# A change to a kernel

A Trainium2 kernel in Tile. Each change is traced through the code before it is run; then its result is given, and at the end why.

## The inputs

From the reference program:

~~~python
D_MODEL = 1024
BATCH = 1
SEQ = 1024
DEPTH = 1
CHUNK = 64
N_ATTN_HEADS = 8
HEAD_DIM = 64
ATTN_WIDTH = N_ATTN_HEADS * HEAD_DIM
CONV_GROUPS = 8
CONV_WIDTH_CH = 512
CONV_K = 3
Q_BLOCK = 128
FFN_HIDDEN = int(math.ceil(8 * D_MODEL / 3 / 256) * 256)
RMS_EPS = 1e-6
_COLS = [ATTN_WIDTH, ATTN_WIDTH, ATTN_WIDTH, N_ATTN_HEADS,
         CONV_WIDTH_CH, CONV_WIDTH_CH, CONV_WIDTH_CH,
         D_MODEL, D_MODEL]
IN_COLS = sum(_COLS)
_SPLITS = list(np.cumsum(_COLS)[:-1])
kernel_name = "hybrid_shortconv_fox_sandwich_block"
_drawn_inputs = setup_inputs
def setup_inputs(seed: int = 0) -> dict:
    key = jax.random.key(seed)
    ks = jax.random.split(key, 12)
    f32 = jnp.float32
    def nrm(k, shape, fan_in):
        return jax.random.normal(k, shape, f32) * (fan_in ** -0.5)
    def gain(k):
        return 1.0 + 0.05 * jax.random.normal(k, (DEPTH, D_MODEL), f32)
    return {
        "x": jax.random.normal(ks[0], (BATCH, SEQ, D_MODEL), f32),
        "norm_mix_pre": gain(ks[1]),
        "norm_mix_post": gain(ks[2]),
        "w_in": nrm(ks[3], (DEPTH, D_MODEL, IN_COLS), D_MODEL),
        "b_f": 2.0 + 0.5 * jax.random.normal(ks[4], (DEPTH, N_ATTN_HEADS), f32),
        "conv_w": nrm(ks[5], (DEPTH, CONV_K, CONV_WIDTH_CH), CONV_K),
        "w_branch": nrm(ks[6], (DEPTH, 2, ATTN_WIDTH, D_MODEL), ATTN_WIDTH),
        "w_out": nrm(ks[7], (DEPTH, D_MODEL, D_MODEL), D_MODEL),
        "norm_ffn_pre": gain(ks[8]),
        "norm_ffn_post": gain(ks[9]),
        "w_gate_up": nrm(ks[10], (DEPTH, D_MODEL, 2 * FFN_HIDDEN), D_MODEL),
        "w_down": nrm(ks[11], (DEPTH, FFN_HIDDEN, D_MODEL), FFN_HIDDEN),
    }
def setup_inputs(seed=0):
    import zlib
    import numpy as np
    out = dict(_drawn_inputs(seed))
    spreads = {}
    factors = {}
    for name, (base, spread) in spreads.items():
        noise = np.random.default_rng([zlib.crc32(name.encode()), seed]).standard_normal(out[name].shape)
        drawn = base * np.exp(spread * noise) if base else spread * noise
        out[name] = __import__('jax').numpy.asarray(drawn.astype(out[name].dtype))
    for name, factor in factors.items():
        out[name] = (out[name] * factor).astype(out[name].dtype)
    return out
~~~

## The kernel

This version passes the check below. Parts that the changes do not touch are left out, as marked.

~~~python
from collections import defaultdict, deque
from contextlib import ExitStack
from types import SimpleNamespace
import concourse.bass as bass
import concourse.tile as tile
from concourse import mybir
from concourse.masks import make_identity, make_upper_triangular
from concourse._compat import with_exitstack
F32 = mybir.dt.float32
F32R = mybir.dt.float32r
AF = mybir.ActivationFunctionType
ALU = mybir.AluOpType
PSUM = bass.MemoryType.PSUM
DRAM = bass.MemoryType.DRAM
P = 128
S = 1024
D = 1024
KT = D // P
ST = S // P
NC = 512
# ... lines 21 to 23 left out
FH = 2816
NF = FH // P
# ... lines 26 to 35 left out
NPRE = 11
B11, B21, B22, T1, T2, T3, T4 = range(7)
A11, A12, A22, S2, S3, S4, S1 = range(7)
# ... lines 39 to 55 left out
):
    n1, n2 = slice(0, NC), slice(NC, S)
    engines = ("tensor", "vector", "scalar", "gpsimd", "sync")
    strict = [()]
    class InOrder:
        def __init__(self, name):
            self.name, self.engine = name, getattr(bass_nc, name)
# ... lines 63 to 79 left out
    def pool(name, bufs=1, side="left", space=None):
        kw = dict(name=name, bufs=bufs)
        if space is not DRAM:
            kw["reuse_waits"] = "tile"
        if space is not None:
            kw["space"] = space
        else:
            kw["side"] = side
        stack = ExitStack()
        ctx.callback(stack.close)
        return stack.enter_context(tc.tile_pool(**kw)), stack.close
    def f32(ap):
        return ap.bitcast(F32)
    def add(o, a, b):
        nc.vector.tensor_tensor(o, a, b, op=ALU.add)
    def sub(o, a, b):
        nc.vector.tensor_tensor(o, a, b, op=ALU.subtract)
    def mul(o, a, b):
        nc.vector.tensor_tensor(o, a, b, op=ALU.mult)
    def pinned(call, *names):
        was, strict[0] = strict[0], names
        call()
        strict[0] = was
    def ahead(call, by=80):
        with tc.high_priority(offset=by):
            call()
    def copy(o, a):
        nc.scalar.activation(o, a, AF.Copy)
    def split(hi, lo, src):
        copy(hi, src)
        sub(lo, src, f32(hi))
    def mm3(ps, a, b, start, stop, **kw):
        ah, al = a
        bh, bl = b
        nc.tensor.matmul(ps, ah, bh, start=start, stop=False, **kw)
        nc.tensor.matmul(ps, ah, bl, start=False, stop=False, **kw)
        nc.tensor.matmul(ps, al, bh, start=False, stop=stop, **kw)
    cpool, _ = pool("const")
    stat, _ = pool("stat", 4, side="right")
    stat.tile([P, 56], F32, name="pad", bufs=1)
    dpool, _ = pool("dram", space=DRAM)
# ... lines 121 to 125 left out
    a_dram = {
# ... lines 127 to 129 left out
    pre_dram = [dpool.tile([2, P, NC], F32, name=f"pre_dram{f}") for f in range(NPRE)]
# ... lines 131 to 144 left out
    def bcast_row(row, p, by=None, **kw):
# ... lines 146 to 150 left out
    def rms_scale(ssq, rest=None, tile_=st_tile, w=1):
        return rms_finish(*rms_root(ssq, rest, tile_, w), tile_, w)
    def rms_root(ssq, rest=None, tile_=st_tile, w=1):
# ... lines 154 to 161 left out
    def rms_finish(va, sq, tile_=st_tile, w=1):
        r0 = tile_("r0", w)
        nc.vector.reciprocal(r0, sq)
        t0, r1 = (tile_(n, w) for n in ("t0", "r1"))
# ... lines 166 to 170 left out
        nc.vector.scalar_tensor_tensor(r1, t0, 1.5, r0, op0=ALU.add, op1=ALU.mult)
        return r1
    zp, z_close = pool("z", side="right")
    def z_tile(name, dt=F32, w=S):
        return zp.tile([P, S], dt, tag="z", name=name, bufs=2)[:, :w]
    h_pool, h_close = pool("h1", side="right")
    def h_pair(name, shape):
        return [h_pool.tile(shape, F32R, name=f"{name}{t}") for t in "hl"]
# ... lines 179 to 187 left out
    ah, ah_close = pool("ah")
# ... lines 189 to 203 left out
    strict[0] = engines
    ap.tile([P, D], F32, tag="hn", name="room", bufs=2)
    xq = deque([load_x(0)])
    for _ in range(4):
# ... lines 208 to 219 left out
    xq.append(load_x(2))
# ... lines 221 to 226 left out
    for _ in range(33):
        nc.tensor.transpose(spin[:, 0, :], ident, ident)
    def split_wv(k, halves="hl"):
        wr = wrs[k].rearrange("p (n c) -> p n c", n=2)
        if "h" in halves:
            copy(wvh[:, k], wr)
        if "l" in halves:
            sub(wvl[:, k], wr, f32(wvh[:, k]))
    def norm_sum(st):
        xt = xq.popleft()
# ... lines 237 to 240 left out
    def norm_rest(st, xt, hn, rs):
        for c in (n1, n2) if st < 2 else (slice(0, D),):
# ... lines 243 to 245 left out
        if st + 3 < ST:
            xq.append(load_x(st + 3))
# ... lines 248 to 251 left out
    hraw = ah.tile([P, KT, NC], F32, name="hraw")
# ... lines 253 to 258 left out
    def upper(st, tps):
        ss = slice(st * P, (st + 1) * P)
        ops = [tuple(t[:, :, ss] for t in b) for b in (hB11, hB21)]
        def rest():
            for q in range(2):
                copy(hraw[:, 4 * q : 4 * q + 4, ss], tps[q])
        return ops, rest
    def turn(st, hn):
        sl = st % 4
        ss = slice(sl * P, (sl + 1) * P)
        tps = [turned(hn, q) for q in range(2)]
        if st < 4:
            ops, rest = upper(st, tps)
            for op, tp in zip(ops, tps):
                split(*op, tp)
            return ops, rest
        b12, b12h, b12l = (
            vf_tile(dt=dt)[:, :NC].rearrange("p (a b) -> p a b", b=P) for dt in (F32, F32R, F32R)
        )
        split(b12h, b12l, tps[0])
        bot = [t[:, :, ss] for t in hB22]
        split(*bot, tps[1])
        copy(b12, tps[0])
        def rest():
            t12, t34 = (
                z_tile(n).rearrange("p (t k s) -> p t k s", t=2, k=4) for n in ("t12", "t34")
            )
            sub(t12[:, 0], b12, hraw[:, 0:4, ss])
            sub(t12[:, 1], tps[1], t12[:, 0])
            sub(t34[:, 0], tps[1], b12)
            sub(t34[:, 1], hraw[:, 4:8, ss], t12[:, 1])
            split(*(t[:, :, :, ss] for t in hT12), t12)
            split(*(t[:, :, :, ss] for t in hT34), t34)
        return [(b12h, b12l), bot], rest
    def w0_tiles():
        return [
            w0.tile([P, KT, P], dt, tag=n, name=n, bufs=1)
            for n, dt in (("r0", F32), ("h0", F32R), ("l0", F32R))
        ]
    PASSES = dict(hh=(0, wvh), lh=(1, wvh), hl=(0, wvl))
    def v_bank():
        return psa.tile([P, 2, NC], F32, tag="pv", name="pv", bufs=2)
    def v_mm(pv, ops, k, which, start=False, stop=False):
        half, w = PASSES[which]
        for n in range(2):
            nc.tensor.matmul(
                pv[:, n, :HV], ops[k // 4][half][:, k % 4, :], w[:, k, n, :],
                start=start, stop=stop,
            )
    def v_out(st, pv):
        vs = av.tile([P, VF + 8], F32, tag="vs", name="vs", bufs=2)[:, :VF]
        copy(vs.rearrange("p (n c) -> p n c", n=2), pv[:, :, :HV])
        nc.gpsimd.dma_start(v_dram[st * P : (st + 1) * P, :], vs[:, :AW])
        return lambda: add(ff[:, st, :], vs[:, AW:VF], bf)
    def v_tile(st, ops, first=None):
        pv = v_bank()
        for k in range(KT):
            src = ops[k // 4]
            for n in range(2):
                mm3(
# ... lines 319 to 324 left out
        if first is not None:
            first()
        v_out(st, pv)()
    def high(op, tp):
        copy(op[0], tp)
    def low(op, tp):
        sub(op[1], tp, f32(op[0]))
    def norm_halves():
        xt = xq.popleft()
        hn = ap.tile([P, D], F32, tag="hn", name="hn", bufs=2)
        sa, sb, rest, neg = (st_tile(n) for n in ("ssq", "nm", "nm", "nm"))
        nc.scalar.activation(hn[:, n1], xt[:, n1], AF.Square, accum_out=sa)
        nc.vector.tensor_tensor_reduce(
            hn[:, n2], xt[:, n2], xt[:, n2], 1.0, 0.0, op0=ALU.mult, op1=ALU.add,
            accum_out=sb,
        )
        nc.vector.tensor_scalar(rest, sb, 1.0 / D, EPS, op0=ALU.mult, op1=ALU.add)
        nc.vector.tensor_scalar(neg, sb, -0.5 / D, -0.5 * EPS, op0=ALU.mult, op1=ALU.add)
        return xt, hn, rms_scale(sa, (rest, neg))
# ... lines 344 to 367 left out
    for k in range(2):
        v0(k, "hh", start=k == 0)
    v0(0, "hl")
    for k in range(2):
        v0(k, "lh")
    v0(1, "hl")
    for k in (2, 3):
        v0(k, "hh")
        v0(k, "lh")
    v0(4, "hh")
    tp1 = [turned(hn1, q) for q in range(2)]
    v0(4, "lh")
    for k in (5, 6, 7):
        for which in ("hh", "lh"):
            v0(k, which)
    v0(2, "hl")
    op1, rest1 = upper(1, tp1)
    for k in (3, 4):
        split_wv(k, "l")
        v0(k, "hl")
# ... lines 388 to 397 left out
    for which in ("hh", "lh", "hl"):
        for k in range(4):
            v1(k, which, start=which == "hh" and k == 0)
    v0(5, "hl")
    for which in ("hh", "lh"):
# ... lines 403 to 405 left out
    hn = norm(2)
    three = norm_sum(3)
    three = norm_rest(3, *three[:2], rms_scale(three[2]))
    cur = turn(2, hn)
    for k in (6, 7):
        v0(k, "hl", stop=k == 7)
    ff0 = v_out(0, pv0)
    rest1()
    for k in range(4, KT):
        v1(k, "hl", stop=k == 7)
    hn = three
    ff1 = v_out(1, pv1)
    ff0()
    ff1()
    sub(mask, tri, ident)
    nc.vector.tensor_scalar(mask, mask, BIG, None, op0=ALU.mult)
    strict[0] = ("vector", "scalar")
    for st in range(2, ST):
        ops, rest = cur
        if st < 4:
            rest()
        if st + 1 < ST:
            cur = turn(st + 1, hn)
        if st + 2 < ST:
            hn = norm(st + 2)
        if st == 3:
            pinned(
                lambda: nc.sync.dma_start(cw, conv_w[0].rearrange("t (c p) -> p t c", p=P)),
                "sync",
            )
        if st + 3 == ST:
            ax_close()
            w0, w0_close = pool("w0", side="right")
            r0, h0, l0 = w0_tiles()
            nc.sync.dma_start(r0, win[:, C_Q : C_Q + P].rearrange("(k p) m -> p k m", p=P))
            split(h0, l0, r0)
        if st + 1 == ST:
            strict[0] = ("vector", "scalar")
        v_tile(st, ops, rest if st + 1 == ST else None)
        if 4 <= st < ST - 1:
            rest()
        if st > 2:
            strict[0] = ()
    ah_close()
    av_close()
    ap_close()
    psa_close()
    wpool, _ = pool("w")
    def flat(t):
        return t.rearrange("p a b -> p (a b)")
    def kblk(t):
        return t.rearrange("p (a b) -> p a b", b=P)
    def wtile(tag, bufs, dt=F32, shape=(P, KT, P)):
        return wpool.tile(list(shape), dt, tag=tag, name=tag, bufs=bufs)
    def raw_t():
        return wtile("raw", 3)
    def hi_t():
        return wtile("hi", 4, F32R)
    def lo_t():
        return wtile("lo", 3, F32R)
    def s4_t():
        return wtile("s4", 1, F32, (P, 4, P))
    def s4h_t():
        return wtile("s4h", 2, F32R, (P, 4, P))
    def s4l_t():
        return wtile("s4l", 2, F32R, (P, 4, P))
    def kmaj(src):
        return src.rearrange("(k p) m -> p k m", p=P)
    LO, UP = slice(0, 4), slice(4, 8)
    def prep_first(src1, there=None):
        if there is None:
            r1 = raw_t()
            nc.sync.dma_start(r1, kmaj(src1))
            h1, l1 = hi_t(), lo_t()
            split(h1, l1, r1)
# ... lines 481 to 487 stand in the diff
        sx = wtile("sx", 1)
        s2, s3 = sx[:, LO], sx[:, UP]
        (pinned if behind else lambda call, _: call())(lambda: sub(s3, a11, a21), "vector")
        s1 = a21
        add(s1, a21, a22)
        sub(s2, s1, a11)
        hx, lx = hi_t(), lo_t()
# ... lines 495 to 509 stand in the diff
    def prep_rest_alone(src1, src2):
        r1 = raw_t()
        nc.sync.dma_start(r1, kmaj(src1))
        return prep_rest(src2, r1, True)
    def bank(psp, name):
        return psp.tile([P, NC], F32, tag="mm", name=name)
    def prod(ps, w, b, first):
        (ah, al), (bh, bl) = w, b
        kw = {} if first else dict(skip_group_check=True)
        for k in range(4):
            mm3(
                ps,
                (ah[:, k, :], al[:, k, :]),
                (bh[:, k, :], bl[:, k, :]),
                first and k == 0,
                k == 3,
                **kw,
            )
    def t_(tmp, name):
        return tmp.tile([P, NC], F32, tag=name, name=name)
    def strassen_firsts(ws, hb, psp, tmp):
        b1s = [bank(psp, "b1") for _ in ws]
        p1s = [t_(tmp, "c21") for _ in ws]
        for w, b1, p1 in zip(ws, b1s, p1s):
            prod(b1, w["A11"], hb[B11], True)
            copy(p1, b1)
        for w, b1 in zip(ws, b1s):
            prod(b1, w["A12"], hb[B21], False)
        return list(zip(b1s, p1s))
    def strassen(w, hb, psp, tmp, p1=None, mid=None):
        b1 = None
        if p1 is None:
            b1 = bank(psp, "b1")
            prod(b1, w["A11"], hb[B11], True)
            p1 = t_(tmp, "c21")
            copy(p1, b1)
        b2, b3 = bank(psp, "b2"), bank(psp, "b3")
        prod(b2, w["S2"], hb[T2], True)
        c12 = t_(tmp, "c12")
        add(c12, p1, b2)
        prod(b3, w["S1"], hb[T1], True)
        c22 = t_(tmp, "c22")
        add(c22, p1, b3)
        if b1 is not None:
            prod(b1, w["A12"], hb[B21], False)
        prod(b2, w["S3"], hb[T3], False)
        add(c22, c22, b2)
        if mid is not None:
            mid()
        prod(b3, w["S4"], hb[B22], False)
        add(c12, c12, b3)
        prod(b2, w["A22"], hb[T4], False)
        c21 = p1
        add(c21, p1, b2)
        return b1, c12, c21, c22
    class Pairs:
        def __init__(self, srcs, prep=None):
            self.srcs = deque(srcs)
            self.q = deque()
            self.prep = prep or prep_pair
        def more(self):
            if self.srcs and len(self.q) < 2:
                self.q.append(self.prep(*self.srcs.popleft()))
        def get(self, more=True):
            while more and len(self.q) < 2 and self.srcs:
                self.more()
            return self.q.popleft()
    t0_, t0_close = pool("att0")
    pp, pp_close = pool("p", 2)
    pst, pst_close = pool("pst", space=PSUM)
    psm, psm_close = pool("psm", 6, space=PSUM)
    def wcols(c0):
        return win[:, c0 : c0 + P]
    jobs = [("qk", j, C_Q + j * P, C_K + j * P) for j in range(4)]
    for m in (0, 2):
        for i in (m, m + 1):
            jobs.append(("z", i, C_GC + i * P, C_HC + i * P))
        jobs.append(("gb", m, C_GB + m * P, C_GB + (m + 1) * P))
    jobs += [("gate", d, C_GATE_C + d * P, C_GATE_A + d * P) for d in range(8)]
    pairs = Pairs([(wcols(a), wcols(b)) for _, _, a, b in jobs[2:]])
    def forget_sums():
        tmp = s4_t().rearrange("p a b -> p (a b)").rearrange("p (n s h) -> n p s h", n=8, s=ST)
# ... lines 592 to 604 left out
        sub(d1, ea, d1)
        ru = ft("ru")
        nc.vector.reciprocal(ru, u1)
        mul(d1, d1, ru)
# ... lines 609 to 616 left out
    def forget_store(logf, pre):
        cps = bank(psm, "cps")[:, : ST * H].rearrange("p (s h) -> p s h", s=ST)
# ... lines 619 to 621 left out
        copy(cs_, cps.rearrange("p s h -> p h s"))
        return cs_
    def forget_turn(cs_):
        ctp = bank(psm, "ctp")[:, :P]
        nc.tensor.transpose(ctp[: H * ST, :], cs_.rearrange("p h s -> p (h s)"), ident)
        cT = t0_.tile([H * ST, P], F32, tag="cT", name="cT")
        copy(cT, ctp[: H * ST, :])
# ... lines 629 to 637 left out
    def k_load(j):
        kl = flat(lo_t()) if j % 2 else z_tile("kl", F32R)
        nc.sync.dma_start(f32(kl), qk_dram[j][1])
        qks[j] = [None, kl]
    def q_load(j):
        qks[j][0] = flat(raw_t()) if j else z_tile("q0")
        nc.sync.dma_start(qks[j][0], qk_dram[j][0])
    def qk_tiles(j):
        stacks[j] = flat(hi_t()), flat(lo_t()), flat(hi_t()), qks[j][1]
    def split_q(j, c):
        qq, (qh, ql, _, _) = qks[j][0], stacks[j]
# ... lines 649 to 652 left out
    def split_k(j, c):
        _, _, kh, kl = stacks[j]
        copy(kh[:, c], f32(kl[:, c]))
        if c.stop == S:
            return lambda: sub(kl, f32(kl), f32(kh))
    def load_v(j):
        if j:
            t = t1.tile([P, ST, P], F32, tag="v", name="v", bufs=2)
        else:
            t = z_tile("v0").rearrange("p (s c) -> p s c", c=P)
# ... lines 663 to 666 left out
    def qk(j, i):
# ... lines 668 to 670 left out
        sps = [pss.tile([P, 2, NC], F32, tag="S", name="sp", bufs=2) for _ in range(1 + wide)]
        parts = [(0, n // 2), (n // 2, n)] if wide else [(0, n)]
        qi = slice(i * P, (i + 1) * P)
        for b, (k0, k1) in enumerate(parts):
            for x, (q_, k_) in enumerate(((qh, kh), (qh, kl), (ql, kh))):
                for e in range(2):
                    r = slice(e * HD, (e + 1) * HD)
# ... lines 678 to 695 left out
    def p_tile(t, e):
        if (t, e) not in ps_:
            if t == 1:
                ps_[t, e] = flat(wtile("sx", 1) if e else raw_t())
# ... lines 700 to 730 left out
    def turn_bank(t, e, half, engine, at_=None):
# ... lines 732 to 735 left out
        if (t, e) not in ptTs:
            ptTs[t, e] = (
                t1.tile([P, ST, P], F32, tag="pT", name="ptT", bufs=6)
                if t
                else raw_t()
            )
        if at_ is None:
# ... lines 743 to 750 left out
        def drain():
            if engine == "ACT":
                copy(o, a)
# ... lines 754 to 766 left out
    def last_pair(w):
        ma, mb = (pst.tile([P, NC], F32, tag=t, name=t) for t in ("ma", "mb"))
        def pr(ps, a, b, first):
            prod(ps, w[a], h1b[b], first)
        c21, c12, c22, c11 = (t_(pp, n) for n in ("c21", "c12", "c22", "so"))
# ... lines 772 to 815 left out
        for slot, (row, half) in enumerate(((k, 1), (k, 0), (4 + k, 0), (4 + k, 1))):
# ... lines 817 to 835 left out
    def wb_load(n):
# ... lines 837 to 849 left out
        first = (A12, A11, S2, S4)[c]
# ... lines 851 to 875 left out
    for hh, hl in (hT12, hT34):
        h1b += [(hh[:, b], hl[:, b]) for b in range(2)]
    for ij, (kind, j, _, _) in enumerate(jobs):
# ... lines 879 to 888 left out
        if ij < 2:
            if ij == 0:
                r1 = raw_t()
                nc.sync.dma_start(r1, kmaj(wcols(jobs[1][2])))
                t0_.tile([P, S], F32, tag="p", name="room", bufs=2)
                h1, l1 = (
                    kblk(t0_.tile([P, S], F32R, tag="cb", name=n, bufs=2)) for n in ("h1", "l1")
# ... lines 896 to 907 left out
            _, c12, c21, c22 = strassen(w, h1b, psm, pp, p1, mid)
        elif ij < len(jobs) - 1:
# ... lines 910 to 916 left out
            c11, c12, c21, c22 = strassen(w, h1b, psm, pp, None, mid)
        else:
# ... lines 919 to 922 left out
            c11, c12, c21, c22 = last_pair(w)
# ... lines 924 to 963 left out
        for _, store in work:
# ... lines 965 to 973 left out
    um = um_pool.tile([P, KT, S], F32, name="um")
# ... lines 975 to 979 left out
            tp_.tile([P, 4, NC], F32R, tag=f"y{t}{n}", name=f"y{t}{n}", bufs=1) for t in "hl"
# ... lines 981 to 983 left out
        return tp_.tile([P, NC], F32, tag="sg", name="sg", bufs=4)
    t1, t1_close = pool("att1")
    strict[0] = engines
# ... lines 987 to 1000 left out
    was, sgs = {}, {}
# ... lines 1002 to 1007 left out
        for n, ns in enumerate((n1, n2)):
# ... lines 1009 to 1014 left out
    def branch_a(d, n, psp, tag):
        ns = (n1, n2)[n]
        ps = psp.tile([P, NC], F32, tag=tag, name="pba")
# ... lines 1018 to 1033 left out
    def inverse_rows(j, psp, tag, bufs=1):
        tr = psp.tile([P, 4, P], F32, tag=tag, name="tr", bufs=bufs)[: 2 * ST, 0, :]
        nc.tensor.transpose(tr, invs[j], ident)
        def drain():
# ... lines 1038 to 1043 left out
            rb = rbs[j] = tp_.tile([P, S], F32, tag="rb", name="rb", bufs=1)
# ... lines 1045 to 1071 left out
    def divide(j, n):
        ns = (n1, n2)[n]
# ... lines 1074 to 1087 left out
            h, l = (wtile("raw", 3, F32R) for _ in range(2))
# ... lines 1089 to 1092 left out
        for hl, t in enumerate((h, l)):
# ... lines 1094 to 1098 left out
        tb[B11] = tuple(khalf(wtile("raw", 3, F32R)) for _ in range(2))
# ... lines 1100 to 1103 left out
        tb[T1] = khalf(wtile("raw", 3, F32R)), khalf(wtile("sx", 1, F32R))
# ... lines 1105 to 1110 left out
    cuts, at = defaultdict(list), defaultdict(list)
# ... lines 1112 to 1217 left out
    psm, psm_close = pool("psm2", 8, space=PSUM)
# ... lines 1219 to 1231 left out
    PAIRS = ST // 2
    firsts, s3 = [None] * PAIRS, [None] * PAIRS
# ... lines 1234 to 1251 left out
    def sums(i, t):
        a11, a12, a21, a22 = blocks(i)
        s3[i] = t
# ... lines 1255 to 1260 left out
    p_s = [
        x for _ in range(2) for x in kept_halves(t0_.tile([P, S], F32, tag="cb", name="p_s", bufs=2))
    ]
    v_s, u_s = ([temps[:, 4 * i + u, :] for u in range(4)] for i in range(2))
    def gate(d, ns, sg=None):
        sg = sg_tile() if sg is None else sg
# ... lines 1267 to 1269 left out
        (wh, wl), (bh, bl) = wb[o], tb[b]
# ... lines 1271 to 1282 left out
    for _ in range(5):
# ... lines 1284 to 1311 left out
    strict[0] = ("tensor", "sync")
# ... lines 1313 to 1318 left out
        for _ in range(2)
# ... lines 1320 to 1329 left out
        x for t in (wtile("raw", 3), wtile("sx", 1)) for x in kept_halves(flat(t))
    ]
    late = {u: [gate(2 * u + 1 - x, n2, late.pop(0)) for x in range(2)] for u in (3, 0)}
    strict[0] = ("tensor", "sync", "vector", "scalar")
# ... lines 1334 to 1349 left out
    for u in range(4):
        load_wo(B21, u)
    for u in range(4):
        prod_b(pbanks[u], A22, u, T4, False)
        copy(v_s[u], pbanks[u])
        prod_b(vbanks[u], A12, u, B21, False)
        copy(u_s[u], vbanks[u])
        for x, t in enumerate((v_s[u], u_s[u])):
            sg = late[u][x]
            merge(2 * u + 1 - x, n2, sg, t, sg)
        if u == 0:
            first_ops(0, [s4h_t(), s4h_t()], [s4l_t(), s4l_t()])
            sums(0, s4_t())
            first_ops(1, hi_t(), lo_t())
    strict[0] = ("sync",)
    for n, o in ((3, T1), (2, T2)):
# ... lines 1366 to 1368 left out
    strict[0] = ()
# ... lines 1370 to 1373 left out
    psm, psm_close = pool("psm3", 4, space=PSUM)
    wy, wy_close = pool("wy", side="right")
    fe, fe_close = pool("fe", 2)
    ep, ep_close = pool("e")
    for n, o in ((4, T3), (5, T4)):
# ... lines 1379 to 1381 left out
    for o in (T3, T4):
# ... lines 1383 to 1385 left out
    def st2(name, bufs=2):
# ... lines 1387 to 1393 left out
    strict[0] = ("vector",)
    for i in range(2, PAIRS):
        first_ops(i, hi_t(), lo_t())
    for i in range(1, PAIRS):
        sums(i, ep.tile([P, 4, P], F32, name="s3") if i == 3 else sx[:, 4 * i - 4 : 4 * i])
    strict[0] = ()
    def load_xt(st):
        xt = ep.tile([P, D], F32, name="xt") if st % 3 == 2 else z_tile("xt")
# ... lines 1402 to 1405 left out
    qas, qbs = ([st2(n, PAIRS) for _ in range(PAIRS)] for n in ("qa", "qb"))
    wob = [t and both(t) for t in wo]
    b1s, b3s, c22s = {}, {}, {}
    def first(i):
        b1s[i] = pk.tile([P, NC], F32, tag="p1", name="p1")
        prod(b1s[i], firsts[i]["A11"], wob[B11], True)
        t = raw_t() if i < 3 else ep.tile([P, KT, P], F32, name="keep")
        keeps.append(flat(t))
        copy(keeps[i][:, n2], b1s[i])
    def second(i):
        q = bank(psm, "q")
        prod(q, firsts[i]["A12"], wob[B21], True)
        add(keeps[i][:, n1], keeps[i][:, n2], q)
        square(keeps[i][:, n1], qas[i][:, 0:1])
    def rest_ops(i):
        a = slice(2 * i * P, (2 * i + 1) * P)
        b = slice((2 * i + 1) * P, (2 * i + 2) * P)
        hx, lx = hi_t(), lo_t()
        split(hx[:, LO], lx[:, LO], um[:, LO, a])
        h1, l1 = hi_t(), lo_t()
        split(h1, l1, um[:, :, b])
        split(hx[:, UP], lx[:, UP], s3[i])
        h4, l4 = s4h_t(), s4l_t()
        split(h4, l4, um[:, UP, a])
        return dict(
            S2=(hx[:, LO], lx[:, LO]), S3=(hx[:, UP], lx[:, UP]),
            S1=(h1[:, LO], l1[:, LO]), A22=(h1[:, UP], l1[:, UP]),
            S4=(h4, l4),
        )
    def p_s2(i):
        prod(b1s[i], rests[i]["S2"], wob[T2], False)
        copy(keeps[i][:, n2], b1s[i])
    def p_s1(i):
        b3s[i] = bank(psm, "b3")
        prod(b3s[i], rests[i]["S1"], wob[T1], True)
    def p_s3(i):
        prod(b1s[i], rests[i]["S3"], wob[T3], False)
        c22s[i] = t_(fe, "c22")
        def keep():
            copy(c22s[i], b1s[i])
            add(c22s[i], c22s[i], b3s[i])
        ahead(keep)
        square(c22s[i], qbs[i][:, 1:2])
    def p_s4(i):
        prod(b3s[i], rests[i]["S4"], wob[B22], False)
        add(keeps[i][:, n2], keeps[i][:, n2], b3s[i])
        square(keeps[i][:, n2], qbs[i][:, 0:1])
    def p_a22(i):
        prod(b1s[i], rests[i]["A22"], wob[T4], False)
        square(b1s[i], qas[i][:, 1:2])
    def e_norm(i):
# ... lines 1457 to 1460 left out
        xp = [xts.popleft() for _ in range(2)]
        ssq = st2("ssq")
        for e, parts in enumerate(
            (((slice(0, D), keeps[i]),), ((n1, b1s[i]), (n2, c22s[i])))
        ):
            for ns, c in parts:
                nc.vector.scalar_tensor_tensor(
                    tt[e][:, ns], c, rs[:, e : e + 1], gpo[:, ns], op0=ALU.mult, op1=ALU.mult
                )
            add(xp[e], xp[e], tt[e])
            rows_ = slice((2 * i + e) * P, (2 * i + e + 1) * P)
# ... lines 1472 to 1474 left out
        for e in range(2):
# ... lines 1476 to 1478 left out
            if 2 * i + 3 + e < ST:
                xts.append(load_xt(2 * i + 3 + e))
        turned.append(tt)
    def e_turn(i):
        for e in range(2):
            st = 2 * i + e
            ss = slice(st * P, (st + 1) * P)
            for q in range(2):
                tp = psm.tile([P, 4, P], F32, tag="mm", name="tp")
# ... lines 1488 to 1494 left out
                ahead(lambda: copy(um[:, 4 * q : 4 * q + 4, ss], tp))
    for step in (first, second):
        step(0)
        step(1)
    for step in (first, second):
        step(2)
        step(3)
    wo[B22] = x_tile(0)
    wob[B22] = both(wo[B22])
    for k in range(4):
        load_wo(B22, k)
    def f_src(f):
        return wgu[:, f * P : (f + 1) * P], wgu[:, FH + f * P : FH + (f + 1) * P]
    FIRSTS = [*range(2, NPRE), 0, 1]
    begun, kept = {}, {}
    def f_begin(n, b1, p1):
        f = FIRSTS[n]
        w, _ = prep_first(f_src(f)[0])
        prod(b1, w["A11"], hb[B11], True)
        pinned(lambda: copy(p1, b1), *(("scalar",) if n >= 8 else ()))
        if f > 1:
            nc.gpsimd.dma_start(pre_dram[f][0], p1)
        begun[n] = w, b1, p1
    def f_end(n, c11):
        f = FIRSTS[n]
        w, b1, p1 = begun.pop(n)
        prod(b1, w["A12"], hb[B21], False)
        copy(c11, b1)
        if f > 1:
            nc.gpsimd.dma_start(pre_dram[f][1], c11)
        else:
            kept[f] = p1, c11
    h2b11 = x_tile(1)
    hb = [both(h2b11)]
    def half_split(b, i):
        ss = slice(2 * i * P, (2 * i + 2) * P)
        split(hb[b][0][:, :, ss], hb[b][1][:, :, ss], um[:, (LO, UP)[b], ss])
    def h2_sums(sl):
        a = slice(sl * P, (sl + 1) * P)
        b = slice(NC + sl * P, NC + (sl + 1) * P)
        b11, b12 = um[:, 0:4, a], um[:, 0:4, b]
        b21, b22 = um[:, 4:8, a], um[:, 4:8, b]
        u, w = wtile("sx", 1), kblk(z_tile("w"))
        sub(u[:, LO], b12, b11)
        sub(u[:, UP], b22, u[:, LO])
        sub(w[:, LO], b22, b12)
        sub(w[:, UP], b21, u[:, UP])
        for o, t in ((T2, u[:, UP]), (T1, u[:, LO]), (T3, w[:, LO]), (T4, w[:, UP])):
            split(hb[o][0][:, :, a], hb[o][1][:, :, a], t)
    rests = [rest_ops(0)]
    p_s2(0)
    p_s1(0)
    for i in range(PAIRS):
        if i + 1 < PAIRS:
            rests.append(rest_ops(i + 1))
        if i:
            p_s1(i)
        p_s3(i)
        if i > 1:
            e_turn(i - 2)
            half_split(B11, i - 2)
        if i + 1 < PAIRS:
            p_s2(i + 1)
        if i == 2:
            hb.append(both(x_tile(2)))
        if i > 1:
            half_split(B21, i - 2)
        p_s4(i)
        p_a22(i)
        e_norm(i)
    hb.append(None)
    hb += [both(x_tile(n, p)) for n, p in ((0, wx), (3, wx), (4, wy), (5, wy))]
    sx = flat(wtile("sx", 1))
    early = [sx[:, n1], sx[:, n2], t_(fe, "c22"), t_(fe, "c22")]
    def begin_early(f):
        if f == 2:
            raw_t()
        f_begin(f, pk.tile([P, NC], F32, tag="p1", name="b1"), early[f])
    def end_early(f):
        f_end(f, flat(s4_t()))
    begin_early(0)
    e_turn(2)
    begin_early(1)
    end_early(0)
    begin_early(2)
    end_early(1)
    begin_early(3)
    e_turn(3)
    end_early(2)
    end_early(3)
    ep_close()
    fe_close()
    psm_close()
    pk_close()
    psm, psm_close = pool("psm4", 8, space=PSUM)
    hc_pool, hc_close = pool("hc")
    fp, fp_close = pool("f", 2)
    hch = hc_pool.tile([P, 4, NC], F32R, name="hch")
    hcl = hc_pool.tile([P, 4, NC], F32R, name="hcl")
    hb[B22] = hch, hcl
    def first_tile(n, name, slot):
        f = FIRSTS[n]
        return um[:, slot, (n1, n2)[f]] if f < 2 else t_(fp, name)
    for n in range(4, NPRE + 1):
        if n < NPRE:
            f_begin(n, bank(psm, "b1"), first_tile(n, "c21", 7))
        if n > 4:
            f_end(n - 1, first_tile(n - 1, "c12", 6))
        if n < 8:
            h2_sums(n - 4)
        if n == 8:
            for sl in range(4):
                a = slice(sl * P, (sl + 1) * P)
                b = slice(NC + sl * P, NC + (sl + 1) * P)
                pinned(lambda: split(hch[:, :, a], hcl[:, :, a], um[:, UP, b]), "scalar")
# ... lines 1610 to 1620 stand in the diff
        sub(ops["S3"], ops["A11"], y1[:, n2])
        sub(ops["S2"], ops["S1"], ops["A11"])
# ... lines 1623 to 1663 stand in the diff
    yb_close()
    gp, gp_close = pool("g")
    gfo = gp.tile([P, D], F32, name="gfo")
    tl = [gp.tile([P, 2, NC], F32, name=f"tl{g}") for g in range(NG)]
    gp.tile([P, D], F32, tag="x2", name="room", bufs=4)
    gp.tile([P, 2, NC], F32, tag="graw", name="room", bufs=4)
    tk = [gp.tile([P, 2, NC], F32, name=f"tk{g}") for g in range(NG)]
    count = {"raw": 0, "ops": 1}
    SETS = TAIL
    def cut(t, g):
        return t[:, : min(2, NK - 2 * g)]
    def g_tile(tag, bufs, dt=F32):
        return gp.tile([P, 2, NC], dt, tag=tag, name=tag, bufs=bufs)
    def d_raw():
        count["raw"] += 1
        n = count["raw"]
        return pairs_of(raw_t()) if n < 3 or n % 2 else g_tile("graw", 4)
    def d_ops():
        n = count["ops"] % SETS
        count["ops"] += 1
        hi = [
            pairs_of(hi_t()) if 2 * n + x < 4 else g_tile("ghi", 2 * SETS - 4, F32R)
            for x in range(2)
        ]
        lo = [
            pairs_of(lo_t()) if 2 * n + x < 3 else g_tile("glo", 2 * SETS - 3, F32R)
            for x in range(2)
        ]
        return (hi[0], lo[0]), (hi[1], lo[1])
    def load_w(h, cols, g, t=None):
        t = cut(d_raw() if t is None else t, g)
        nc.sync.dma_start(t, wd[h][:, 2 * g : min(2 * g + 2, NK), cols])
        return t
    def moving(o, g):
        k, l = cut(tk[g], g), cut(tl[g], g)
        if o == "B11":
            load_w(0, n1, g, k)
            return k, None
        if o == "B21":
            w = load_w(1, n1, g)
            def then():
                if g == 0:
                    load_w(0, n1, g, k)
                sub(k, load_w(0, n2, g), k)
            return w, then
        if o == "T1":
            def then():
                load_w(1, n2, g, l)
                sub(k, l, k)
            return k, then
        if o == "B22":
            def then():
                load_w(0, n1, g, l)
                sub(l, k, l)
            return l, then
        if o == "T2":
            return k, lambda: sub(k, load_w(1, n1, g), k)
        return l if o == "T3" else k, None
    def prep_down(a, b, g):
        ra = cut(d_raw(), g)
        nc.sync.dma_start(
            ra, a_dram[a][g].rearrange("k p c -> p k c")[:, : min(2, NK - 2 * g)]
        )
        rb, then = moving(b, g)
        ha, hb_ = d_ops()
        ha, hb_ = (tuple(cut(t, g) for t in x) for x in (ha, hb_))
        split(*ha, ra)
        split(*hb_, rb)
        if then is not None:
            then()
        return ha, hb_
    prods = [
        ("A11", "B11"), ("A12", "B21"), ("S1", "T1"), ("S4", "B22"),
        ("S2", "T2"), ("S3", "T3"), ("A22", "T4"),
    ]
    jobs_d = deque([(a, b, g) for a, b in prods for g in range(NG)][1:])
    ready = deque([down0])
    def get_down():
        while jobs_d and len(ready) < 3:
            ready.append(prep_down(*jobs_d.popleft()))
        return ready.popleft()
    def banks():
        return [bank(psm, "pd") for _ in range(4)]
    def down(acc, ops, k, sl, start, stop, first):
        (ah, al), (bh, bl) = ops
        ss = slice(sl * P, (sl + 1) * P)
        kw = {} if first else dict(skip_group_check=True)
        mm3(
            acc[sl], (ah[:, k, ss], al[:, k, ss]), (bh[:, k, :], bl[:, k, :]),
            start, stop, **kw,
        )
    def product(acc, first, done, tail=1, between=None):
        for g in range(NG - tail):
            ops = get_down()
            for k in range(min(2, NK - 2 * g)):
                for sl in range(4):
                    at = 2 * g + k
                    down(acc, ops, k, sl, first and at == 0, at == NK - 1, first)
# ... lines 1762 to 1767 left out
        for sl in range(4):
            for g, ops in late:
                for k in range(min(2, NK - 2 * g)):
                    down(acc, ops, k, sl, False, 2 * g + k == NK - 1, first)
            done(sl)
    def quarter(slot):
        return [um[:, slot + sl // 2, (sl % 2) * NC : (sl % 2 + 1) * NC] for sl in range(4)]
    p1, c22, c11, c12 = (quarter(s_) for s_ in (4, 6, 0, 2))
    def wide(name, w=4):
        return gp.tile([P, w], F32, name=name)
    sums = {n: wide(f"sum_{n}") for n in ("c11", "c12", "c22", "c21", "both", "rest", "neg")}
    wide("pad", 72)
    def sq_scale(o, c, key, sl):
        junk = gp.tile([P, NC], F32, tag="junk", name="junk", bufs=2)
        nc.scalar.activation(junk, c, AF.Square, accum_out=sums[key][:, sl : sl + 1])
        mul(o, c, gfo[:, n1 if key in ("c11", "c21") else n2])
# ... lines 1784 to 1787 left out
    def finish(tile_, xt, rs, parts):
        for ns, c in parts:
            nc.vector.scalar_tensor_tensor(c, c, rs, xt[:, ns], op0=ALU.mult, op1=ALU.add)
            nc.sync.dma_start(o2d[tile_ * P : (tile_ + 1) * P, ns], c)
    rs0, xts0 = [], []
    def rows_0(sl):
        if sl == 0:
            for t in range(4):
                xts0.append(load_x2(t))
                sq_scale(c12[t], c12[t], "c12", t)
            add(sums["both"], sums["c11"], sums["c12"])
            rs0.append(rms_scale(sums["both"], None, wide, 4))
        finish(sl, xts0[sl], rs0[0][:, sl : sl + 1], ((n1, c11[sl]), (n2, c12[sl])))
    xts1 = []
    def rows_1(sl):
        xts1.append(load_x2(4 + sl))
        sq_scale(c22[sl], c22[sl], "c22", sl)
        if sl == 3:
            for n, f in (("rest", 1.0), ("neg", -0.5)):
                nc.vector.tensor_scalar(
                    sums[n], sums["c22"], f / D, f * EPS, op0=ALU.mult, op1=ALU.add
                )
    def last(sl):
        sq_scale(p1[sl], xb[sl], "c21", sl)
        one = slice(sl, sl + 1)
        rs = rms_scale(sums["c21"][:, one], [sums[n][:, one] for n in ("rest", "neg")])
        finish(4 + sl, xts1[sl], rs, ((n2, c22[sl]), (n1, p1[sl])))
    def to(dst, how, *src):
        return lambda sl: how(dst[sl], *(t[sl] for t in src))
    pinned(lambda: ready.extend(prep_down(*jobs_d.popleft()) for _ in range(2)), "sync")
    xb = banks()
    product(xb, True, to(p1, copy, xb))
    nc.sync.dma_start(gfo, norm_ffn_post[0].partition_broadcast(P))
    yb_ = banks()
    product(yb_, True, to(c11, add, p1, yb_))
    zb = banks()
    product(zb, True, to(c22, copy, zb))
    product(
        zb, False, to(c12, copy, zb),
        between=lambda sl: sq_scale(c11[sl], c11[sl], "c11", sl),
    )
    product(xb, False, to(c12, add, c12, xb))
    product(xb, False, to(c22, add, c22, xb), between=rows_0)
# ... lines 1831 to 1840 left out
def kernel(**inputs):
# ... lines 1842 to 1850 left out
    for name in _INS:
        a = _np.ascontiguousarray(inputs[name])
        arrays[f"in_{name}_dram"] = a
        args.append(
            nc.dram_tensor(
                f"in_{name}_dram", a.shape, _mybir.dt.from_np(a.dtype), kind="ExternalInput"
            ).ap()
        )
    for i, (shape, dtype) in enumerate(_OUTS):
        dt = _mybir.dt.from_np(_np.dtype(dtype))
        args.append(nc.dram_tensor(f"out_{i}_dram", shape, dt, kind="ExternalOutput").ap())
# ... lines 1862 to 1865 left out
~~~

## The check

Each version is built for the chip and then run in the instruction-level simulator with its race detector on. The run must end, and the outputs must be finite and agree with the reference within bounds. A version can fail by a data race, a semaphore race, a deadlock, NaN or inf, wrong values, a read of memory that it has not written, or a refusal by the build. The simulator fills memory that was never written with NaN and refuses most reads of bytes that still belong to an earlier tile. Tile gives a tile its slot at its first write; tiles of one tag take their slots in the order in which the code first writes them, while other ready work may be reordered; a deadlock over slots is found when the kernel is built.

## Change 1, to the kernel above

~~~diff
--- before.py
+++ after.py
@@ -481,7 +481,7 @@
         else:
             r1, h1, l1 = there
         return dict(A11=(h1[:, LO], l1[:, LO]), A12=(h1[:, UP], l1[:, UP])), r1
-    def prep_rest(src2, r1, behind=False):
+    def prep_rest(src2, r1, behind=False, keep=None):
         r2 = raw_t()
         nc.sync.dma_start(r2, kmaj(src2))
         a11, a12, a21, a22 = r1[:, LO], r1[:, UP], r2[:, LO], r2[:, UP]
@@ -495,15 +495,17 @@
         split(hx, lx, sx)
         h2, l2 = hi_t(), lo_t()
         split(h2, l2, r2)
-        s4 = s4_t()
+        ops = dict(
+            S2=(hx[:, LO], lx[:, LO]), S3=(hx[:, UP], lx[:, UP]),
+            S1=(h2[:, LO], l2[:, LO]), A22=(h2[:, UP], l2[:, UP]),
+        )
+        s4 = a12 if keep == "there" else s4_t()
         sub(s4, a12, s2)
+        if keep:
+            return {**ops, "S4": s4, "raw": r1}
         h4, l4 = s4h_t(), s4l_t()
         split(h4, l4, s4)
-        return dict(
-            S2=(hx[:, LO], lx[:, LO]), S3=(hx[:, UP], lx[:, UP]),
-            S1=(h2[:, LO], l2[:, LO]), A22=(h2[:, UP], l2[:, UP]),
-            S4=(h4, l4),
-        )
+        return {**ops, "S4": (h4, l4)}
     def prep_pair(src1, src2):
         w, r1 = prep_first(src1)
         return {**w, **prep_rest(src2, r1)}
@@ -1610,11 +1612,15 @@
     wd = wdn.rearrange("(k h p) d -> h p k d", h=2, p=P)
     def pairs_of(t):
         return flat(t).rearrange("p (a b) -> p a b", a=2)
+    def y_base(k):
+        return 4 * (k % 2) if k < 4 else 0
     def y_slot(f):
-        return um[:, 4 * (f // 2 % 2) + f % 2, :]
+        return um[:, y_base(f // 2) + f % 2, :]
     def y_sums(k):
         y1, y2 = y_slot(2 * k), y_slot(2 * k + 1)
-        u = um[:, 4 * (k % 2) + 2 : 4 * (k % 2) + 4, :].rearrange("p a (b c) -> p (a b) c", b=2)
+        u = um[:, y_base(k) + 2 : y_base(k) + 4, :].rearrange(
+            "p a (b c) -> p (a b) c", b=2
+        )
         ops = dict(A11=y1[:, n1], A12=y2[:, n1], A22=y2[:, n2])
         ops |= {f"S{n + 1}": u[:, n] for n in range(4)}
         add(ops["S1"], y1[:, n2], ops["A22"])
@@ -1623,41 +1629,190 @@
         sub(ops["S4"], ops["A12"], ops["S2"])
         for o, t in ops.items():
             nc.gpsimd.dma_start(a_dram[o][k // 2][k % 2], t)
+    def gated(f, ns, g, u):
+        y = y_slot(f)[:, ns]
+        nc.scalar.activation(y, g, AF.Sigmoid)
+        mul(y, y, g)
+        mul(y, y, u)
+    class Later:
+        slots = dict(c21=4, c12=5, c22=6)
+        def __init__(self):
+            self.count = dict.fromkeys(self.slots, 0)
+        def tile(self, shape, dt, tag, name):
+            self.count[tag] += 1
+            return um[:, self.slots[tag], (n1, n2)[self.count[tag] % 2]]
+    first2, last2 = slice(0, 2), slice(2, 4)
+    left, right = slice(0, NC // 2), slice(NC // 2, NC)
+    def quarters(t):
+        return {B11: t[:, first2, left], B21: t[:, last2, left], B22: t[:, last2, right]}
+    def b_level():
+        hh, ll = quarters(hch), quarters(hcl)
+        b12 = hch[:, first2, right], hcl[:, first2, right]
+        room = [um[:, s_, n].rearrange("p (a b) -> p a b", a=2) for s_ in (7, 2) for n in (n1, n2)]
+        r1, r2, r3, r4 = room
+        h = {o: f32(t) for o, t in hh.items()}
+        l = {o: f32(t) for o, t in ll.items()}
+        h12, l12 = (f32(t) for t in b12)
+        t2h, t2l, t3h, t3l, t4h, t4l = (
+            t2.tile([P, 2, NC // 2], F32R, name=f"t2{n}{x}") for n in range(3) for x in "hl"
+        )
+        sub(r1, h12, h[B11])
+        sub(r3, l12, l[B11])
+        add(r1, r1, r3)
+        sub(r2, h[B22], r1)
+        add(r2, r2, l[B22])
+        split(t2h, t2l, r2)
+        sub(r3, h[B22], h12)
+        sub(r4, l[B22], l12)
+        add(r3, r3, r4)
+        split(t3h, t3l, r3)
+        sub(r4, h[B21], r2)
+        add(r4, r4, l[B21])
+        split(t4h, t4l, r4)
+        split(*b12, r1)
+        ops = {o: (hh[o], ll[o]) for o in (B11, B21, B22)}
+        return {**ops, T1: b12, T2: (t2h, t2l), T3: (t3h, t3l), T4: (t4h, t4l)}
+    def a_level(s4, raw):
+        a11, a12, a21, a22 = s4[:, first2], s4[:, last2], raw[:, 4:6], raw[:, 6:8]
+        s3_ = raw[:, first2]
+        h0, l0 = s4h_t(), s4l_t()
+        split(h0, l0, s4)
+        sub(s3_, a11, a21)
+        add(a21, a21, a22)
+        sub(a11, a21, a11)
+        sub(a12, a12, a11)
+        h1, l1 = s4h_t(), s4l_t()
+        split(h1, l1, raw[:, UP])
+        za, zb = (kblk(z_tile(n, F32R)) for n in ("l2a", "l2b"))
+        split(za[:, LO], za[:, UP], s4)
+        split(zb[:, first2], zb[:, last2], s3_)
+        return dict(
+            A11=(h0[:, first2], l0[:, first2]), A12=(h0[:, last2], l0[:, last2]),
+            S1=(h1[:, first2], l1[:, first2]), A22=(h1[:, last2], l1[:, last2]),
+            S2=(za[:, 0:2], za[:, 4:6]), S4=(za[:, 2:4], za[:, 6:8]),
+            S3=(zb[:, first2], zb[:, last2]),
+        )
+    def prod2(ps, o, b, first=False):
+        (ah, al), (bh, bl) = o, b
+        for k in range(2):
+            mm3(
+                ps, (ah[:, k, :], al[:, k, :]), (bh[:, k, :], bl[:, k, :]),
+                first and k == 0, k == 1, skip_group_check=True,
+            )
+    def prep_even(f):
+        a, b = f_src(f)
+        w, r1 = prep_first(a)
+        return {**w, **prep_rest(b, r1, keep="own")}
+    def prep_odd(f, even):
+        a, b = f_src(f)
+        w, r1 = prep_first(a)
+        w |= prep_rest(b, r1, keep="there")
+        return w, a_level(even["S4"], r1)
+    class Block:
+        def __init__(self, f, w):
+            self.f, self.w = f, w
+        def a11(self):
+            self.b1, self.p1 = bank(psm, "b1"), t_(later, "c21")
+            prod(self.b1, self.w["A11"], hb[B11], True)
+            copy(self.p1, self.b1)
+        def s2(self):
+            self.b2, self.c12 = bank(psm, "b2"), t_(later, "c12")
+            prod(self.b2, self.w["S2"], hb[T2], True)
+            add(self.c12, self.p1, self.b2)
+        def s1(self):
+            self.b3, self.c22 = bank(psm, "b3"), t_(later, "c22")
+            prod(self.b3, self.w["S1"], hb[T1], True)
+            add(self.c22, self.p1, self.b3)
+        def a12(self):
+            prod(self.b1, self.w["A12"], hb[B21], False)
+        def s3(self):
+            prod(self.b2, self.w["S3"], hb[T3], False)
+            add(self.c22, self.c22, self.b2)
+        def a22(self):
+            prod(self.b2, self.w["A22"], hb[T4], False)
+            add(self.p1, self.p1, self.b2)
+            gated(self.f, n1, self.b1, self.p1)
+        def end(self):
+            gated(self.f, n2, self.c12, self.c22)
+    def two_blocks(x, y, w2, more):
+        tq = um[:, 7, n1]
+        for step in (x.a11, x.s2, x.s1, x.a12, x.s3):
+            step()
+        more()
+        for step in (y.a11, x.a22, y.s2, y.s1, y.a12, y.s3):
+            step()
+        zb_ = bank(psm, "zb")
+        prod2(zb_[:, right], w2["S1"], hb2[T1], True)
+        prod2(zb_[:, left], w2["A11"], hb2[B11])
+        copy(tq[:, left], zb_[:, left])
+        prod2(x.b3[:, left], w2["A12"], hb2[B21])
+        prod2(x.b3[:, right], w2["S4"], hb2[B22])
+        add(x.c12, x.c12, x.b3)
+        prod2(y.b3[:, left], w2["A22"], hb2[T4])
+        add(y.c12, y.c12, y.b3)
+        prod2(zb_[:, left], w2["S2"], hb2[T2])
+        copy(tq[:, right], zb_[:, left])
+        add(x.c12, x.c12, tq)
+        add(x.c12[:, right], x.c12[:, right], zb_[:, right])
+        x.end()
+        y.a22()
+        prod2(zb_[:, left], w2["S3"], hb2[T3])
+        for n in (left, right):
+            add(y.c12[:, n], y.c12[:, n], zb_[:, left])
+        add(y.c12[:, right], y.c12[:, right], zb_[:, right])
+        y.end()
+    def down_first():
+        ra, rb = pairs_of(raw_t()), pairs_of(raw_t())
+        nc.sync.dma_start(ra, a_dram["A11"][0].rearrange("k p c -> p k c"))
+        nc.sync.dma_start(rb, wd[0][:, 0:2, n1])
+        ops = [(pairs_of(hi_t()), pairs_of(lo_t())) for _ in range(2)]
+        split(*ops[0], ra)
+        split(*ops[1], rb)
+        return ops
     rest = Pairs([f_src(f) for f in range(NPRE)], prep_rest_alone)
     for _ in range(2):
         rest.more()
-    whole = Pairs([f_src(f) for f in range(NPRE, NF)])
-    for f in range(NF):
-        if f < NPRE:
-            if f in kept:
-                p1, g1 = kept[f]
-            else:
-                p1 = t_(fp, "c21")
-                nc.gpsimd.dma_start(p1, pre_dram[f][0])
-                g1 = z_tile("c11", w=NC)
-                nc.gpsimd.dma_start(g1, pre_dram[f][1])
-            _, g2, u1_, u2 = strassen(rest.get(False), hb, psm, fp, p1, rest.more)
+    for f in range(NPRE):
+        if f in kept:
+            p1, g1 = kept[f]
         else:
-            g1, g2, u1_, u2 = strassen(whole.get(), hb, psm, fp)
+            p1 = t_(fp, "c21")
+            nc.gpsimd.dma_start(p1, pre_dram[f][0])
+            g1 = z_tile("c11", w=NC)
+            nc.gpsimd.dma_start(g1, pre_dram[f][1])
+        _, g2, u1_, u2 = strassen(rest.get(False), hb, psm, fp, p1, rest.more)
         if f == NPRE - 1:
-            whole.q.append(whole.prep(*whole.srcs.popleft()))
-        yf = y_slot(f)
-        sgs = z_tile("sgf")
-        for g, u, ns in ((g1, u1_, n1), (g2, u2, n2)):
-            sg = sgs[:, ns]
-            nc.scalar.activation(sg, g, AF.Sigmoid)
-            mul(sg, sg, g)
-            mul(yf[:, ns], sg, u)
+            lone = prep_pair(*f_src(NPRE))
+        gated(f, n1, g1, u1_)
+        gated(f, n2, g2, u2)
         if f % 2:
             y_sums(f // 2)
-        if f == NF - 2:
-            ra, rb = pairs_of(raw_t()), pairs_of(raw_t())
-            nc.sync.dma_start(ra, a_dram["A11"][0].rearrange("k p c -> p k c"))
-            nc.sync.dma_start(rb, wd[0][:, 0:2, n1])
-            down0 = [(pairs_of(hi_t()), pairs_of(lo_t())) for _ in range(2)]
-            split(*down0[0], ra)
-            split(*down0[1], rb)
     fp_close()
+    t2, t2_close = pool("t2")
+    later = Later()
+    even = prep_even(NPRE + 1)
+    g1, g2, u1_, u2 = strassen(lone, hb, psm, later)
+    gated(NPRE, n1, g1, u1_)
+    gated(NPRE, n2, g2, u2)
+    ahead_of = {}
+    for f in range(NPRE + 1, NF, 2):
+        odd, w2 = prep_odd(f + 1, even)
+        if f == NPRE + 1:
+            hb2 = b_level()
+            y_sums(NPRE // 2)
+        x, y = Block(f, even), Block(f + 1, odd)
+        def more():
+            if f + 2 < NF:
+                ahead_of["even"] = prep_even(f + 2)
+            else:
+                ahead_of["down"] = down_first()
+        strict[0] = ("tensor",)
+        two_blocks(x, y, w2, more)
+        strict[0] = ()
+        even = ahead_of.get("even")
+        y_sums(f // 2)
+    down0 = ahead_of["down"]
+    t2_close()
     hc_close()
     wy_close()
     wx_close()
~~~

### Trace

1. Hunks.
- `prep_rest` gains `keep`. With it S4 stays raw, in `s4_t()` ("own") or in place in `a12` ("there"). Tags raw(3), hi(4), lo(3), s4(1), s4h/s4l(2).
- `y_base` moves the `um` slots of `y_slot` and `y_sums` for k ≥ 4.
- New `gated`, `Later` (temporaries in `um` slots 4, 5, 6), `b_level`, `a_level`, `prod2`, `Block`, `two_blocks`, `down_first`, pool `t2`, PSUM tag `mm` (8 banks), tag `z`(2). f = 0..10 run as before, f = 11 alone, f = 12..21 in pairs.

2. `um` slots. NF = 22. `y_base` gives 0, 4, 0, 4 for k = 0..3, then 0. f = 0 keeps `p1` in slot 7 n1 and `c11` in slot 6 n1, f = 1 the n2 halves; slots 6, 7 are next written by `y_sums(1)` after f = 3. From k = 4 y lives in slots 0, 1 and sums in 2, 3. `Later` uses 4..6, `tq` slot 7 n1, `room` slots 7 and 2. `b_level` runs before `y_sums(5)` writes slot 2, and no `tq` exists yet. Nothing live is overwritten.

3. Pairing of `y_sums`. The first loop issues k = 0..4, `y_sums(NPRE // 2)` is k = 5 (f = 10, 11), before `x.a22` rewrites slot 0. The pairs f = 12, 14, ..., 20 give k = 6..10. All eleven are stored.

4. `Later` halves. f = 11 takes count 1, n2, for all three tags. Then x takes n1 and y takes n2 in every pair. Each half is written first by `copy(self.p1, ...)`, `add(self.c12, ...)` or `add(self.c22, ...)`, and the two blocks never share bytes.

5. Is `hb[B22]` read after `split(*b12, r1)` overwrites a quarter of `hch`/`hcl`? The last reader is `prod(b3, w["S4"], hb[B22], False)` in `strassen(lone, ...)`, traced before `b_level`. `Block` has no such product. Inside `b_level`, `h12` and `l12` are read into r1, r3, r4 before that split, which is last.

6. Second-level algebra. The product is [S4x; S4y]·B22 with k cut in 0:2 and 2:4, columns in left and right. B side: T1 = B12−B11 (r1), T2 = B22−T1, T3 = B22−B12, T4 = B21−T2, the same signs as `h2_sums`. A side: `raw` is the odd r1 whose UP half holds S4y. S3 = a11−a21 goes to `raw[:, first2]`; the odd a11 there was already consumed by `prep_first` and `prep_rest`. Then S1 = a21+a22, S2 = S1−a11, S4 = a12−S2. `h0` is split before the overwrites, `h1` and `za` after them. `za[:, 0:2]`/`[4:6]` is S2 hi/lo and `[2:4]`/`[6:8]` is S4.

7. Sums. Write P1 = A11B11, P2 = A12B21, P5 = S1T1, P6 = S2T2, P7 = S3T3, P3 = S4B22, Q = A22T4.
- x left: b3 (+P2), `tq` left (P1): C11 = P1+P2.
- x right: b3 (+P3), `tq` right (P1+P6), zb right (P5): C12.
- y left: b3 (+Q), zb left (P1+P6+P7): C21.
- y right: P1+P6+P7 plus P5: C22.
Each b3 also carries the first-level S1·T1, added once to `c12`; `c22` took it earlier in `s1`. First level: `c22` = p1+b3+b2(S2T2+S3T3), `p1` += b2 after A22, as in `strassen`. The values agree.

8. Two groups in `zb_`. Only `prod2(zb_[:, right], ..., True)` starts. The Trainium skill page "PSUM — Partial Sum Buffer" states that a start clears the written-bits of the whole bank and that a later group on disjoint columns then overwrites. So the left half's first matmul overwrites, and later ones add. The b3 halves have their bits set by `s1`, so they accumulate. Outputs are 256 fp32 columns.

9. Operands. `gated` has `activation(y, g)` and each `mul` with at most one PSUM input (`self.b1`). Each `add` has at most one PSUM input. Matmul operands are F32R tiles written by `split`. A pair holds seven `mm` banks of eight.

10. hi/lo slots up to the first pair. Number allocations from `lone`: hi and lo 1..3 (A, X, S1/A22), even 4..6, odd 7..9. lo4 needs lo1, released at lone's A12 product, which needs nothing later. lo7 needs lo4 (`x.a12`), lo8 needs lo5 (`x.s3`), lo9 needs lo6 (`x.a22`). PE order puts `y.a11` (hi7, lo7) before `x.a22` and `y.s1` (lo9) after it. hi7 needs hi3, hi8 hi4, hi9 hi5, all free by `x.s3`. That order is consistent.

11. `more()` inside a pair: next even lo10..12, hi10..12. lo10 needs lo7 (`y.a12`), lo11 needs lo8 (`y.s3`), lo12 needs lo9 (`y.a22`), hi10 needs hi6 (`x.a22`). These are traced before `y.a11`, so could a pinned queue block? `strict[0] = ("tensor",)` pins PE only; scalar and vector may run the later-traced `copy(self.p1, ...)`. `y.a22` waits on `prod2` work, which needs w2, not lo10..12.

12. Tag s4 (one slot). Next even's `s4_t()` needs the current S4 tile released; its last reader is `split(za..., s4)` in the current `a_level`. That needs z slots, held by the previous pair's `za`, `zb`, freed by its `prod2`. For the first pair z holds only `c11` tiles, already read. `sub(s4, a12, s2)` for the next even needs its `sx`; the odd `sx` is released by `split(hx, lx, sx)` on lo8, available after `x.s3`. No cycle forms.

13. raw(3). Pair: even r1 = 1, r2 = 2, odd r1 = 3, r2 = 4, next even 5, 6. Raw 4 needs raw 1, released by `split(h1, l1, r1)` and `sub(s4, a12, s2)`; the latter precedes in trace and depends on the previous `a_level`. Raw 5 needs raw 2 (lo6 split, after the previous `y.a22`). Raw 6 needs raw 3, released when `a_level` ends; it needs s4h/s4l, freed by the previous pair's `prod2` with `w2["A12"]` and `w2["A22"]`. First pair: `h0` follows f = 10's and lone's S4 tiles, both read earlier. All edges point backwards.

14. Last pair, f = 20. `down_first` takes raw 5, 6 and two hi/lo pairs. `a_dram["A11"][0]` was stored by `y_sums(0)` and `y_sums(1)`. Its lo tiles need `y.a12` and `y.s3`, both reachable. `down0` is set; the stale `even` is unused.

15. Space. `t2` holds six tiles of 2·256·4 = 2048 bytes, 12 KiB. It opens after `fp_close()`, which frees three tags × 2 bufs × 2 KiB = 12 KiB, so the total stays level. It closes before `hc_close()`, keeping stack order. `lone` lives in `wpool`, untouched by that close.

16. Forecast. The algebra, slot use and slot order all close. The riskiest access is the start-less `prod2(zb_[:, left], w2["A11"], hb2[B11])`, closed by the preceding `prod2(zb_[:, right], ..., True)`. Next comes the lo chain of step 11, which relies on only PE being pinned; the body of `InOrder` is left out. A pass is expected, with a slot deadlock the likeliest alternative.

Verdict before the run: it passes the check (chance of passing: 77 in 100).

### Result

The version passed the check. It also gave the right result on a Trainium2 chip.

## Why change 1 passed

A near version deadlocked:

~~~text
DeadlockException: Deadlock detected!
Tile tsum_8647 (needed by I-8694, InstTensorTensor from kernel.py::65) is waiting for a slot of tag 'z' of pool 'z' (bufs=2); all of that tag's slots are held by l2a_8681, l2b_8682.
Tile s4h_8989 (needed by I-8991, InstActivation from kernel.py::65) is waiting for a slot of tag 's4h' (without tag= or offset=, a tile's tag is its name) of pool 'w' (bufs=2); all of that tag's slots are held by s4h_8669, s4h_8677.
Tile raw_9075 (needed by I-9076, InstDMACopy from kernel.py::65) is waiting for a slot of tag 'raw' (without tag= or offset=, a tile's tag is its name) of pool 'w' (bufs=3); all of that tag's slots are held by raw_8785, raw_8968, raw_8974.
[cut]
~~~

From that version to this one:

~~~diff
--- before.py
+++ after.py
@@ -1646,10 +1646,9 @@
     def quarters(t):
         return {B11: t[:, first2, left], B21: t[:, last2, left], B22: t[:, last2, right]}
-    def b_level(za):
+    def b_level():
         hh, ll = quarters(hch), quarters(hcl)
         b12 = hch[:, first2, right], hcl[:, first2, right]
-        room = [um[:, 7, n].rearrange("p (a b) -> p a b", a=2) for n in (n1, n2)]
-        za = za.rearrange("p (n a b) -> n p a b", n=2, a=2)
-        r1, r2, r3, r4 = room[0], room[1], za[0], za[1]
+        room = [um[:, s_, n].rearrange("p (a b) -> p a b", a=2) for s_ in (7, 2) for n in (n1, n2)]
+        r1, r2, r3, r4 = room
         h = {o: f32(t) for o, t in hh.items()}
         l = {o: f32(t) for o, t in ll.items()}
@@ -1737,5 +1736,4 @@
             gated(self.f, n2, self.c12, self.c22)
     def two_blocks(x, y, w2, more):
-        zb_ = bank(psm, "zb")
         tq = um[:, 7, n1]
         for step in (x.a11, x.s2, x.s1, x.a12, x.s3):
@@ -1744,4 +1742,5 @@
         for step in (y.a11, x.a22, y.s2, y.s1, y.a12, y.s3):
             step()
+        zb_ = bank(psm, "zb")
         prod2(zb_[:, right], w2["S1"], hb2[T1], True)
         prod2(zb_[:, left], w2["A11"], hb2[B11])
@@ -1796,11 +1795,10 @@
     gated(NPRE, n1, g1, u1_)
     gated(NPRE, n2, g2, u2)
-    y_sums(NPRE // 2)
     ahead_of = {}
     for f in range(NPRE + 1, NF, 2):
-        room = z_tile("tsum") if f == NPRE + 1 else None
         odd, w2 = prep_odd(f + 1, even)
-        if room is not None:
-            hb2 = b_level(room)
+        if f == NPRE + 1:
+            hb2 = b_level()
+            y_sums(NPRE // 2)
         x, y = Block(f, even), Block(f + 1, odd)
         def more():
~~~

The tightest place is tag `z` (`bufs=2`) in the first pair. `a_level` fills both slots with `l2a` and `l2b`. Their last readers are `prod2(zb_[:, left], w2["S2"], hb2[T2])` for `l2a` and `prod2(zb_[:, left], w2["S3"], hb2[T3])` for `l2b`, which need T2 and T3 from `b_level`.

The rule comes from the check's terms, and the message bears it out: a tile takes its slot at its first write, not at the `tile()` call. So `b_level` must not need a `z` slot. The line `room = [um[:, s_, n]... for s_ in (7, 2) for n in (n1, n2)]` keeps that true, since all four temporaries lie in `um`.

The near version called `z_tile("tsum")` before `prep_odd` but first wrote it in `b_level`, after `l2a` and `l2b`. The message shows `tsum_8647` waiting on `l2a_8681` and `l2b_8682`. I-8694 is likely `sub(r3, l12, l[B11])`. T2 and T3 need r3, so neither holder could be released. The `s4h` and `raw` waits likely follow from that cycle.

`y_sums(NPRE // 2)` also writes slot 2 and now follows `b_level`; the other order with this `room` is not run. The moved call `zb_ = bank(psm, "zb")` leaves that tile's first write where it was, in `prod2(zb_[:, right], ...)`. The start-less left half of `zb_` holds by the Trainium skill page "PSUM — Partial Sum Buffer": after one start, disjoint columns overwrite.

The trace in hindsight. Steps 2 and 12 decided it: `room` lies in `um` slots 7 and 2, and `z` holds only spent `c11` tiles when `za` and `zb` arrive.

The trace never joined those two steps into the question of whether `b_level` needs a `z` slot. Step 16 ranked the `zb_` start and the lo chain as riskiest, while the near version broke on `z`. Step 12 names one reader of the odd `sx`; `sub(s4, a12, s2)` reads it too, in place, needing no slot.

Step 11 rested on the left-out body of `InOrder`; the successful build settles that doubt. The chip run settles step 8 for these inputs.

To carry over. When a change adds scratch tiles to a tag with few slots, order them by first write rather than by the `tile()` call, and check that at least one holder's last reader does not depend on a tile still waiting for that tag.
